# A change to a kernel

A Trainium2 kernel in raw Bass. Each change is traced through the code before it is run; then its result is given, and at the end why.

## The inputs

From the reference program:

~~~python
D_MODEL = 1024
BATCH = 1
SEQ = 2048
DEPTH = 1
DEC_BATCH = 8
DEC_SEQ = 4
PAST_LEN = 2048
PAGE_SIZE = 128
W_GROUP = D_MODEL // 4
D_MIX = 4 * W_GROUP
N_HEADS = 4
HEAD_DIM = W_GROUP // N_HEADS
N_IN_COLS = 9 * W_GROUP
CONV_A = 4
CONV_B = 3
RGLRU_C = 8.0
POOL_WINDOWS = (2, 4, 8, 16)
POOL_BUF = max(POOL_WINDOWS) - 1
POOL_GROUP = W_GROUP // len(POOL_WINDOWS)
D_FF = 4 * D_MODEL
Q_BLOCK = 128
SB_BIAS_INIT = -7.0
ALPHA = (2.0 * DEPTH) ** 0.25
BETA = (8.0 * DEPTH) ** -0.25
LN_EPS = 1e-5
kernel_name = "hybrid_parallel_heads_decode_step"
~~~

The reference program's inputs, by name, type and shape:

~~~text
x_prompt: float32 [1, 2048, 1024]
x_sample: float32 [8, 4, 1024]
cache_k: float32 [1, 160, 128, 4, 64]
cache_v: float32 [1, 160, 128, 4, 64]
state_rglru_h: float32 [1, 8, 256]
state_conv_a: float32 [1, 8, 3, 256]
state_conv_b: float32 [1, 8, 2, 256]
state_pool: float32 [1, 8, 15, 256]
page_table: int32 [8, 16]
ln_in_g: float32 [1024]
ln_in_b: float32 [1024]
w_in: float32 [1, 1024, 2304]
conv_a_w: float32 [1, 4, 256]
conv_a_b: float32 [1, 256]
lru_wa: float32 [1, 4, 64, 64]
lru_ba: float32 [1, 256]
lru_wx: float32 [1, 4, 64, 64]
lru_bx: float32 [1, 256]
lru_lambda: float32 [1, 256]
conv_b_w: float32 [1, 3, 256]
sb_bias: float32 [1, 4]
pool_w: float32 [1, 4, 64, 64]
pool_scale: float32 [1, 256]
w_out: float32 [1, 1024, 1024]
ln1_g: float32 [1, 1024]
ln1_b: float32 [1, 1024]
w_ff1: float32 [1, 1024, 4096]
w_ff2: float32 [1, 4096, 1024]
ln2_g: float32 [1, 1024]
ln2_b: float32 [1, 1024]
~~~

## The kernel

This version passes the check below. Parts that the changes do not touch are left out, as marked.

~~~python
from contextlib import ExitStack, contextmanager
import numpy as np
import concourse.bass as bass
from concourse import mybir
F32 = mybir.dt.float32
F32R = mybir.dt.float32r
I32 = mybir.dt.int32
ACT = mybir.ActivationFunctionType
ALU = mybir.AluOpType
P = 128
D = 1024
KT = D // P
SEQ = 2048
DECB, DECT = 8, 4
SMP = DECB * DECT
# ... lines 16 to 35 left out
HD = 64
NH = 4
PAGE = 128
NPG = 16
PAST = NPG * PAGE
# ... lines 41 to 44 left out
CHW = 512
# ... lines 46 to 50 left out
X_AT = 0
# ... lines 52 to 54 left out
BUFA, BUFB, BUFP = 3, 2, 15
WINDOWS = (2, 4, 8, 16)
XA, GA, XB, GB, GC, Q, K, V, XP = range(9)
ORDER = [(g, c) for g in (XA, GA, XB, GC, GB, XP, K, V, Q) for c in (0, 1)]
AT = {gc: n for n, gc in enumerate(ORDER)}
# ... lines 60 to 95 left out
def tile_at(n):
    kind, b, q, i = step_at(n)
    if kind == "out":
        return NC_IN + i
    if kind == "late":
        return AT[V, i]
    if kind == "up":
# ... lines 103 to 111 left out
CH = SEQ // CHW
SETS = [(c, h, a) for c in range(CH) for h in range(NH) for a in range(c, -1, -1)]
N_SETS, N_UNITS = len(SETS), 4 * len(SETS)
FIRST = [SETS.index((c, h, c)) for c in range(CH) for h in range(NH)]
# ... lines 116 to 122 stand in the diff
        SLOT_AT[base_of(_b) + 8 + _j] = ALONE + sum(SHARE[:_b]) + _j
ROWS2 = (1, 2, 4, 6)
STAT_AT = {base_of(b) + r: (b + 1, which) for b in range(NB - 1) for which, r in enumerate((65, 67))}
# ... lines 126 to 160 left out
def p_taus(j, half):
    tau = 2 * (j - 78) + half
    return [tau] if 0 <= tau < ALONE else []
V_AT_STEP = {78: 0, 81: 1, 83: 2}
V_AT_SLOT = {24: 3, 40: 4, 60: 5, 80: 6, 110: 7}
def v_made(h, a):
    return 2 * a + h // 2
def v_tiles_done(tau):
    return len(V_AT_STEP) + len([t for t in V_AT_SLOT if t < tau])
TOPS = [t for t in range(N_UNITS) if SETS[t // 4][0] == SETS[t // 4][2]]
def last_bank(half, m):
    if half == 0:
        return (N_P + N_STEPS - 3 + m) % 3
    return last_bank(0, m - 1) if m else 3
def unit(t):
    v, i = divmod(t, 4)
    c, h, a = SETS[v]
    return v, i, CHW if a < c else (i + 1) * P, a == c
def build(nc, x_all, w_all, pvec, lnp, rows2, gates_a, gates_x, poolw, sbh, sbr, masks, ident_d, ck, cv, ptab,
          st_h, st_a, st_b, st_p, y_out, kv_out, so_out):
    ctx = ExitStack()
    with ctx:
        def sb(name, shape, dt=F32, stack=ctx):
            return stack.enter_context(nc.sbuf_tensor(name, shape, dt))
        def sb_at(name, shape, dt, mod, stack=ctx):
            short = (mod - (nc.sbuf_base + 31) // 32 * 32) % LINES
            if short:
                sb(f"before_{name}", [P, short // 4], F32, stack)
            return sb(name, shape, dt, stack)
        def sem(name):
# ... lines 191 to 197 stand in the diff
        raw = sb("w_raw", [P, 2, KT * P])
        whl = [sb_at(f"w_hi_lo_{n}", [P, WT], F32R, W_AT[n]) for n in range(2)]
        pv = sb("pv", [P, 2, NPV])
# ... lines 201 to 203 left out
        bias_h = sb("bias_h", [P, NH + 1])
        nbias_h = sb("nbias_h", [P, NH + 1])
# ... lines 206 to 264 left out
        with ExitStack() as e:
            ah = sb_at("a_hi", [P, KT, BLK], F32R, X_AT, e)
# ... lines 267 to 271 left out
            hf = sb("h_full", [P, 2, BLK], F32, e)
            ptb = sb("ptb", [1, DECB * NPG], I32, e)
# ... lines 274 to 286 stand in the diff
                kqs = sb("qkv_sample", [P, 6, SMP], F32, e4)
                knw = sb("k_new_hi_lo", [P, 2, 2, SMP], F32R, e4)
                vnw = sb("v_new", [SMP, 2 * P], F32, e4)
                wnw = sb("w_new", [SMP, DECB, 16], F32, e4)
                sel = sb("row_pairs", [P, 2, 4, 8], F32, e4)
                ycs = sb("ycs", [P, 2, SMP], F32, e4)
                with ExitStack() as e5:
                    nS = sb("n_sample", [P, PAST + SMP + 1], F32, e5)
                    qw = sb_at("q_windows", [P, 2368], F32R, X_AT, e5)
                    zS = sb("z_sample", [P, CHW], F32, e5)
                    zlow = sb("z_low_part", [P, CHW], F32, e5)
# ... lines 298 to 302 left out
            wc = sb_at("w_hi_lo_c", [P, WT], F32R, W_AT[2], e)
# ... lines 304 to 307 left out
            ytm = sb("y_low_part", [HD, CHW], F32, e)
            ych = sb("y_head", [HD, CHW], F32, e)
# ... lines 310 to 368 left out
        s_sscan, s_ws, s_wsT, s_wsc = sem("sample_scan"), sem("w_sample_made"), sem("w_sample_transposed"), sem("wT_sample_copied")
        s_yzero, s_vac, s_yrow, s_ysel = sem("y_rows_zeroed"), sem("y_sample_summed"), sem("y_rows_copied"), sem("y_rows_paired")
# ... lines 371 to 381 stand in the diff
        s_yh, s_yl = sem("y_hi_made"), sem("y_lo_made")
        s_step, s_oev, s_ft = sem("step_done"), sem("outproj_evacuated"), sem("forward_transposed")
# ... lines 384 to 445 left out
        def _(sp):
            n_const = [0]
            def const(dst, src):
                sp.dma_start(dst, src).then_inc(s_const, 16)
# ... lines 450 to 454 left out
            def load_rows(b):
                if b >= 2:
                    sp.wait_ge(s_bt, (b - 1) * KT)
                for j in range(NR):
                    at = b * BLK + j * ROW
                    for first, last in ROW_PARTS:
                        sp.dma_start(x_rows(b)[first:last, j, :], x_all[at + first:at + last]).then_inc(
# ... lines 462 to 466 left out
            def store_stage(j):
                p, b = P_STEPS[j]
                g, c = PORD[p]
                dst = kv_out[2 * (g == V) + c] if g in (K, V) else proj_d[AT[g, c]]
                sp.wait_ge(s_ev1, j + 1)
                sp.dma_start(dst[:, b * BLK:(b + 1) * BLK], stage[:, j % STG, :]).then_inc(s_stg[j % STG], 16)
# ... lines 473 to 520 left out
            def load_q(w):
                c, h = divmod(w, NH)
                stored(Q, h // 2, c)
                rows = proj_d[AT[Q, h // 2], HD * (h % 2):HD * (h % 2) + HD, c * CHW:(c + 1) * CHW]
                if w:
                    sp.wait_ge(s_qlo, w)
                for half in range(2):
                    sp.dma_start(qst[HD * half:HD * half + HD, :], rows).then_inc(s_qin, 16)
            def load_k(v):
                c, h, a = SETS[v]
                stored(K, h // 2, a)
                rows = kv_out[h // 2, HD * (h % 2):HD * (h % 2) + HD, a * CHW:(a + 1) * CHW]
                if v:
                    sp.wait_ge(s_klo, v)
                for half in range(2):
                    sp.dma_start(kst[HD * half:HD * half + HD, :], rows).then_inc(s_kin2, 16)
            def load_v_rows(m):
# ... lines 538 to 558 stand in the diff
                if tau + 3 in V_AT_SLOT:
                    load_v_rows(V_AT_SLOT[tau + 3])
                if tau % 4 == 3 and tau // 4 < N_SETS:
# ... lines 562 to 566 left out
                if tau % 4 == 3 and (tau - 7) // 4 in FINAL:
                    w = FINAL.index((tau - 7) // 4)
                    c, h = divmod(w, NH)
                    sp.wait_ge(s_yc, w + 1)
                    sp.dma_start(y_d[4 + h // 2, HD * (h % 2):HD * (h % 2) + HD, c * CHW:(c + 1) * CHW], ych[:, :]).then_inc(s_yc_st, 16)
            def cols(b):
                return slice(b * BLK, (b + 1) * BLK)
# ... lines 574 to 595 left out
            def sample_inputs():
                sp.wait_ge(s_yc_st, 16 * CH * NH)
# ... lines 598 to 636 left out
            for n in range(N_STEPS):
# ... lines 638 to 645 left out
                if n - KT in (2, 3):
                    i = n - KT - 2
                    sp.wait_ge(s_lev, i + 1)
                    sp.dma_start(kv_out[2 + i, :, (NB - 1) * BLK:], stage[:, i, :]).then_inc(s_late, 16)
# ... lines 650 to 656 left out
                    store_row(b - 1, ROWS2.index(r - 1))
                if b < NB - 1:
                    if r == (20 if b < 3 else 28):
                        load_x1(b + 1)
                    if r == (40 if b < 3 else 50):
                        load_y(b + 1)
                    if r == 52:
                        load_y_attention(b + 1)
                if b == 3:
                    if r == 0:
                        sample_inputs()
                    if r == 51:
                        sp.wait_ge(s_yse, 4)
                        for c in range(2):
                            sp.dma_start(y_d[4 + c, :, SEQ:TOK], ycs[:, c, :]).then_inc(s_yst, 16)
            for j in range(NR):
                for half in range(2):
                    at = (NB - 1) * BLK + j * ROW
                    sp.wait_ge(s_row2, 2 * j + half + 1)
                    for first, last in ROW_PARTS:
                        sp.dma_start(y_out[at + first:at + last, half * 512:half * 512 + 512],
                                     nat3[first:last, j, half * 512:half * 512 + 512]).then_inc(s_out, 16)
            sp.wait_ge(s_out, 16 * NR * (NB - 1) + 64 * NR)
        @block.tensor
        def _(pe):
            def turn_back(b, k):
# ... lines 683 to 687 left out
                for j in range(NR):
                    ins = pe.transpose(PS[:, 4 + k % 4, j * ROW:(j + 1) * ROW], x_rows(b)[0:ROW, j, k * P:(k + 1) * P],
                                       ident[0:ROW, 0:ROW])
                ins.then_inc(s_bt, 1)
            def project(j, amid=(), turned=()):
# ... lines 693 to 695 left out
                    pe.wait_ge(s_ev1, j - 2)
                out = PS[:, j % 3, 0:BLK]
                for k in range(KT):
# ... lines 699 to 706 stand in the diff
                            turn_back(1, d)
                    w_h, w_l = w_at(wp_hi(p), k), w_at(wp_lo(p), k)
                    pe.matmul(out, w_h, x_hi(b)[:, k, :], start=(k == 0), stop=False)
# ... lines 710 to 750 left out
            def scores(t):
                v, i, w, top = unit(t)
                if i == 0:
                    pe.wait_ge(s_klo, v + 1)
                    if v in FIRST:
                        pe.wait_ge(s_qlo, FIRST.index(v) + 1)
                if t:
# ... lines 758 to 804 stand in the diff
                pe.wait_ge(s_kqs, 96)
                for hp in range(2):
                    ins = pe.transpose(PS[0:SMP, 4, hp * P:(hp + 1) * P], kqs[:, 4 + hp, :], ident[:, :])
                ins.then_inc(s_vnt, 1)
                pe.wait_ge(s_qw, 2 * NH)
                pe.wait_ge(s_kn, 1)
                pe.wait_ge(s_yc, CH * NH)
# ... lines 812 to 891 left out
            def free_bank(n):
                kind, b, q, i = step_at(n)
# ... lines 894 to 901 left out
            def dense(n, groups=range(KT)):
                kind, b, q, i = step_at(n)
# ... lines 904 to 1048 left out
        def _(act):
            own = Tally(act, s_act)
            def split_hi(p):
# ... lines 1052 to 1056 left out
                act.activation(halves(wp_hi(p)), raw_halves(p), ACT.Copy).then_inc(s_wh, 1)
            def norm(src, dst, j, col):
                act.activation(dst, src, ACT.Identity, bias=nmr[0:ROW, col:col + 1], scale=rstd[0:ROW, col:col + 1]).then_inc(s_nat, 1)
# ... lines 1060 to 1062 left out
            def block_norm(b):
                act.wait_ge(s_nmr, b + 1)
                for j, width in ((0, D), (2, D // 2)):
                    row = x_rows(b)[0:ROW, j, 0:width]
                    act.activation(row, row, ACT.Identity, bias=nmr[0:ROW, j:j + 1], scale=rstd[0:ROW, j:j + 1]).then_inc(s_nat, 2)
            def block_back(b, ks):
                for k in ks:
                    if k % 2 == 0:
                        act.wait_ge(s_bt, b * KT + k + 1)
                        place_free(act, s_xl, b, k)
                        act.activation(x_full(b, k), PS[:, 4 + k % 4, 0:BLK], ACT.Identity, bias=ln_gb[:, 1, k:k + 1],
                                       scale=ln_gb[:, 0, k:k + 1]).then_inc(s_xfa, 1)
# ... lines 1075 to 1077 left out
                    act.activation(x_hi(b)[:, k, :], x_full(b, k), ACT.Copy).then_inc(s_xh, 1)
            def put_out(j):
# ... lines 1080 to 1082 left out
                act.activation(stage[:, j % STG, :], PS[:, j % 3, 0:BLK], ACT.Copy).then_inc(s_ev1, 1)
# ... lines 1084 to 1111 left out
            def a_act(n):
# ... lines 1113 to 1116 left out
                act.activation(ar[:, :], PS[:, 6, 0:BLK], ACT.Sigmoid, bias=pv[:, c, PBA:PBA + 1]).then_inc(s_agev, 1)
                act.wait_ge(s_agp, 2 * n + 2)
                act.activation(ai[:, :], PS[:, 7, 0:BLK], ACT.Sigmoid, bias=pv[:, c, PBX:PBX + 1]).then_inc(s_agev, 1)
                wait_apart(act, s_agev, 2 * n + 1)
                act.activation(at[:, :], ar[:, :], ACT.Exp, scale=lam[:, c, 2:3])
                own.op(act.activation(ar[:, :], ar[:, :], ACT.Tanh, scale=lam[:, c, 7:8]))
# ... lines 1123 to 1125 left out
            def d_act(n):
# ... lines 1127 to 1129 left out
                act.activation(d6[:, :], PS[:, 5, 0:BLK], ACT.Copy, bias=0.0, scale=pv[:, n // NB, PSC:PSC + 1]).then_inc(s_dev, 1)
            def round_q(w):
                act.wait_ge(s_qin, 32 * (w + 1))
                if w >= 2:
                    act.wait_ge(s_z, 4 * FIRST[w - 1])
                act.activation(qs[:, w % 2, :], qst[:, :], ACT.Copy).then_inc(s_qhi, 1)
            def round_k(v):
                act.wait_ge(s_kin2, 32 * (v + 1))
# ... lines 1138 to 1146 stand in the diff
                act.wait_ge(s_z, t + 1)
# ... lines 1148 to 1183 stand in the diff
                if n >= N_STEPS:
                    return
                if n >= 3:
                    act.wait_ge(s_step, n - 2)
                act.wait_ge(s_raw[n % 2], 16 * (NC_IN // 2 + 1 + n // 2))
                act.activation(halves(w_hi(n)), raw_halves(n), ACT.Copy).then_inc(s_wh, 1)
            def hidden(n):
                kind, b, q, i = step_at(n)
# ... lines 1192 to 1201 left out
                act.activation(hh[:, i, :], hf[:, f % 2, :], ACT.Copy).then_inc(s_hh, 1)
            def late_out(i):
                act.wait_ge(s_step, KT + i + 1)
                act.activation(stage[:, i, :], PS[:, (N_P + KT + i) % 3, 0:BLK], ACT.Copy).then_inc(s_lev, 1)
            def split_y(b, g):
# ... lines 1207 to 1213 left out
                act.activation(ah[:, k:k + 2, :], yin[:, k:k + 2, :], ACT.Copy).then_inc(s_yh, 1)
# ... lines 1215 to 1218 left out
            def half_copies(done):
                for j in range(NR):
                    act.wait_ge(s_fh, done + j + 1)
                    act.activation(nat3[0:ROW, j, 0:512], PS[0:ROW, 4 + j, :], ACT.Copy).then_inc(s_fc, 1)
# ... lines 1223 to 1228 left out
            def norm1_square(b, o):
                act.wait_ge(s_del, KT * (b - 1) + o)
                act.activation(lspr[:, :] if o == 1 else lsq[:, :], ldev[:, :], ACT.Square,
                               scale=(o / (o + 1.0) if o < KT else KT) ** 0.5).then_inc(s_sq, 1)
            def norm1_hi(b, which):
                act.wait_ge(s_spr if which else s_sum, b)
                act.activation(lhl[:, 0, :], lspr[:, :] if which else lsum[:, :], ACT.Copy).then_inc(s_lhi, 1)
# ... lines 1236 to 1238 left out
            def norm1_x_hi(b, ks):
                for k in ks:
                    act.wait_ge(s_lny, (b - 1) * KT + k + 1)
                    act.activation(ah[:, k, :], xr[:, k, :], ACT.Identity, bias=ln_gb[:, 3, k:k + 1]).then_inc(s_xh, 1)
            def norm1_x_whole(b, ks):
                for k in ks:
                    act.wait_ge(s_xl, (NB + b) * KT + k + 1)
                    act.activation(xr[:, k, :], xr[:, k, :], ACT.Identity, bias=ln_gb[:, 3, k:k + 1]).then_inc(s_xfin, 1)
            def norm1_back(ks):
                for k in ks:
                    if k % 2 == 0:
                        act.wait_ge(s_bt, NB * KT + k + 1)
                        act.activation(xr[:, k, :], PS[:, 4 + k % 4, 0:BLK], ACT.Identity, bias=ln_gb[:, 3, k:k + 1],
                                       scale=ln_gb[:, 2, k:k + 1]).then_inc(s_xfa, 1)
# ... lines 1253 to 1255 left out
                    act.activation(ah[:, k, :], xr[:, k, :], ACT.Copy).then_inc(s_xh, 1)
            def norm2_std(b, j):
                row_std(NR * (b + 1) + j)
            def z_low(e):
# ... lines 1260 to 1268 left out
                act.activation(zlow[HD * half:HD * half + HD, 0:w], PS[HD - HD * half:P - HD * half, 3, at_:at_ + w], ACT.Copy).then_inc(s_zlow, 1)
            def sample_sigmoids(c):
# ... lines 1271 to 1274 left out
                act.activation(nS[:, cols], zS[:, 0:w], ACT.Sigmoid, bias=nbias_h[:, NH:NH + 1], scale=-HD ** -0.5).then_inc(s_sns, 1)
            def pages_hi(u):
# ... lines 1277 to 1280 left out
                act.activation(ghl[:, u % 2, 0, :], src, ACT.Copy).then_inc(s_ghi, 1)
            def sample_w_copy(k):
# ... lines 1283 to 1286 left out
                act.activation(wsp[:, t:t + 4, :, :].rearrange("p j b r -> p (j b r)"), PS[:, 4 + 2 * (k % 2), :], ACT.Copy).then_inc(s_wsc, 1)
            def sample_rows(b):
                four, g = divmod(b, 4)
                rows = slice(32 * g, 32 * g + 16)
                act.wait_ge(s_vac, four + 1)
                act.wait_ge(s_yzero, 1)
                act.activation(yrow[rows, four, :], PS[rows, 3 + 3 * four, 0:2 * P], ACT.Copy).then_inc(s_yrow, 1)
            def sample(r):
                if r == K_AT - 1:
                    act.wait_ge(s_vnt, 1)
                    act.activation(vnw[:, :], PS[0:SMP, 4, 0:2 * P], ACT.Copy).then_inc(s_vnw, 1)
# ... lines 1298 to 1313 left out
            for j in range((NB - 1) * GRP, N_P):
                if j == NB * GRP:
                    act.wait_ge(s_const, CONST_ALL)
                    act.wait_ge(s_lam, 1)
                    own.up(act.activation(lam[:, :, 1], lam[:, :, 0], ACT.Exp, scale=-1.0))
# ... lines 1319 to 1321 left out
                if j == FIN_AT + 7:
                    round_q(0)
                    round_k(0)
# ... lines 1325 to 1332 stand in the diff
                if j in SPLIT:
                    split_hi(SPLIT[j])
# ... lines 1335 to 1342 left out
            for n in range(N_STEPS + 1):
                b, r = divmod(n - PRE, STEPS_B)
# ... lines 1345 to 1359 left out
                if n == KT - 3:
                    act.wait_ge(s_yl, 4)
                    half_copies(0)
                    act.activation(std[0:ROW, :], ident[0:ROW, 0:NR], ACT.Sqrt).then_inc(s_root, 1)
# ... lines 1364 to 1393 left out
        def _(dve):
            own = Tally(dve, s_dve)
            def split_lo(p):
                dve.wait_ge(s_wh, p + 1)
                dve.tensor_tensor(halves(wp_lo(p)), raw_halves(p), halves(wp_hi(p)).bitcast(F32), ALU.subtract).then_inc(s_wl, 1)
            def block_var(b):
# ... lines 1400 to 1416 left out
                dve.tensor_scalar(var[0:ROW, :], mv[0:ROW, :, 1], EPS, None, ALU.add).then_inc(s_ve, 1)
            def block_nmr(b):
# ... lines 1419 to 1426 left out
                for j, start in ((1, 0), (2, D // 2), (3, 0)):
                    row = x_rows(b)[0:ROW, j, start:D]
                    dve.tensor_scalar(row, row, rstd[0:ROW, j:j + 1], nmr[0:ROW, j:j + 1], ALU.mult, ALU.add).then_inc(s_natv, 1)
            def block_back(b, ks):
                for k in ks:
                    if k % 2:
                        dve.wait_ge(s_bt, b * KT + k + 1)
                        place_free(dve, s_xh, b, k)
                        dve.tensor_scalar(x_full(b, k), PS[:, 4 + k % 4, 0:BLK], ln_gb[:, 0, k:k + 1], ln_gb[:, 1, k:k + 1],
                                          ALU.mult, ALU.add).then_inc(s_xfd, 1)
# ... lines 1437 to 1519 left out
            def a_rest(n):
# ... lines 1521 to 1527 left out
                first = ah_[:, (n + 1) % 2, BLK - 1:BLK] if b else 0.0
# ... lines 1529 to 1540 left out
            def b_mix(n):
# ... lines 1542 to 1544 left out
                first = 0 if b else BUFB
# ... lines 1546 to 1558 left out
            def d_mix(n):
# ... lines 1560 to 1585 left out
                for rows, t in ((low, d1), (high, d2)):
                    own.up(dve.scalar_tensor_tensor(out=d5[rows, 0:n0], in0=t[rows, BUFP:BUFP + n0], scalar=pv[rows, c, PINV:PINV + 1],
                                                    in1=x[rows, BUFP:BUFP + n0], op0=ALU.mult, op1=ALU.subtract))
                    if b == NB - 1:
                        own.up(dve.scalar_tensor_tensor(out=d5[rows, n0:BLK].rearrange("p (b t) -> p b t", b=DECB),
                                                        in0=ext_at(t, BUFP)[rows][:, :, BUFP:], scalar=pv[rows, c, PINV:PINV + 1],
                                                        in1=ext_at(x, BUFP)[rows][:, :, BUFP:], op0=ALU.mult, op1=ALU.subtract))
                own.sync()
                if b == 0:
                    for rows, t in ((low, d1), (high, d2)):
                        own.up(dve.tensor_tensor(d5[rows, 0:16], t[rows, BUFP:BUFP + 16], mask[rows, DECT + 16 * c:DECT + 16 * c + 16],
                                                 ALU.mult))
                    own.sync()
                    op(dve.tensor_tensor(d5[:, 0:16], d5[:, 0:16], x[:, BUFP:BUFP + 16], ALU.subtract))
                dve.sem_inc(s_dmean, 1)
            def round_q(w):
                dve.wait_ge(s_qhi, w + 1)
                dve.tensor_tensor(qs[HD:P, w % 2, :], qst[HD:P, :], qs[HD:P, w % 2, :].bitcast(F32), ALU.subtract).then_inc(s_qlo, 1)
# ... lines 1604 to 1613 stand in the diff
                dve.wait_ge(s_car, t + 1)
                if top:
                    dve.wait_ge(s_masked, 2 * TOPS.index(t) + 2)
                n_t = nP[:, t % 5, :]
                dve.tensor_tensor_scan(rev(n_t[:, 0:w]), rev(n_t[:, 0:w]), rev(n_t[:, 0:w]), n_t[:, w:w + 1], ALU.mult,
                                       ALU.bypass).then_inc(s_scan2, 1)
            def mult(t):
# ... lines 1621 to 1648 stand in the diff
                if n >= N_STEPS:
                    return
                dve.wait_ge(s_wh, n + (NC_IN + 1))
                dve.tensor_tensor(halves(w_lo(n)), raw_halves(n), halves(w_hi(n)).bitcast(F32), ALU.subtract).then_inc(s_wl, 1)
            def result(n):
                kind, b, q, o = step_at(n)
                dve.wait_ge(s_step, n + 1)
                ps = PS[:, (N_P + n) % 3, 0:BLK]
                if kind == "out":
                    if o == 0:
                        dve.wait_ge(s_x1in, 16 * (b + 1))
                    dve.scalar_tensor_tensor(out=xr[:, o, :], in0=xr[:, o, :], scalar=ALPHA, in1=ps, op0=ALU.mult,
                                             op1=ALU.add).then_inc(s_oev, 1)
                elif q == 0:
# ... lines 1663 to 1666 left out
                    dve.scalar_tensor_tensor(out=acc[:, o, :], in0=xr[:, o, :], scalar=ALPHA, in1=ps, op0=ALU.mult,
                                             op1=ALU.add).then_inc(s_fev, 1)
                else:
                    dve.tensor_tensor(acc[:, o, :], acc[:, o, :], ps, ALU.add).then_inc(s_fev, 1)
            def hidden_lo(n):
                kind, b, q, i = step_at(n)
                f = b * FT + q * KT + i
                dve.wait_ge(s_hh, f + 1)
                dve.tensor_tensor(hl[:, i, :], hf[:, f % 2, :], hh[:, i, :].bitcast(F32), ALU.subtract).then_inc(s_hl, 1)
            def split_y(b, g):
                k = KORD[2 * g]
                dve.wait_ge(s_yh, b * 4 + g + 1)
                dve.tensor_tensor(al[:, k:k + 2, :], yin[:, k:k + 2, :], ah[:, k:k + 2, :].bitcast(F32), ALU.subtract).then_inc(s_yl, 1)
            def row_var(e):
# ... lines 1681 to 1687 left out
                dve.tensor_scalar(var[0:ROW, j:j + 1], mv[0:ROW, j, 1:2], EPS, None, ALU.add).then_inc(s_ve, 1)
# ... lines 1689 to 1692 left out
            def half_stats(done):
                for j in range(NR):
                    dve.wait_ge(s_fc, done + j + 1)
                    own.up(dve.bn_stats(bn[0:ROW, j, 0, :], nat3[0:ROW, j, 0:512]))
            def half_rstd(e):
# ... lines 1698 to 1704 left out
                dve.tensor_scalar(var[0:ROW, :], mv[0:ROW, :, 1], EPS, None, ALU.add).then_inc(s_ve, NR)
# ... lines 1706 to 1711 left out
            def norm1_halves():
                half_rstd(0)
                half_nmr(0)
                for j in range(NR):
                    row = nat3[0:ROW, j, 0:512]
                    dve.tensor_scalar(row, row, rstd[0:ROW, j:j + 1], nmr[0:ROW, j:j + 1], ALU.mult, ALU.add).then_inc(s_natd, 1)
            def token_half(half, m):
                cols = slice(2 * ROW * half, 2 * ROW * half + 2 * ROW)
                dve.wait_ge(s_hstep, 3 * half + m + 1)
                dve.tensor_tensor(acc[:, KT - 3 + m, cols], acc[:, KT - 3 + m, cols], PS[:, last_bank(half, m), cols],
                                  ALU.add).then_inc(s_hev, 1)
            def last_rows(js, between):
# ... lines 1724 to 1732 left out
                dve.tensor_scalar(var[0:ROW, two], mv[0:ROW, two, 1], EPS, None, ALU.add).then_inc(s_ve, 2)
# ... lines 1734 to 1744 left out
                for j in js:
                    for half in range(2):
                        row = nat3[0:ROW, j, half * 512:half * 512 + 512]
                        dve.scalar_tensor_tensor(out=row, in0=row, scalar=rstd[0:ROW, j:j + 1],
                                                 in1=gb2[0:ROW, 1, half * 512:half * 512 + 512], op0=ALU.mult,
                                                 op1=ALU.add).then_inc(s_row2, 1)
# ... lines 1751 to 1800 left out
            def norm1_back(ks):
                for k in ks:
                    if k % 2:
                        dve.wait_ge(s_bt, NB * KT + k + 1)
                        dve.tensor_scalar(xr[:, k, :], PS[:, 4 + k % 4, 0:BLK], ln_gb[:, 2, k:k + 1], ln_gb[:, 3, k:k + 1],
                                          ALU.mult, ALU.add).then_inc(s_xfd, 1)
                for k in ks:
                    dve.wait_ge(s_xh, NB * KT + k + 1)
                    dve.tensor_tensor(al[:, k, :], xr[:, k, :], ah[:, k, :].bitcast(F32), ALU.subtract).then_inc(s_xl, 1)
            def norm2_row(b, j):
# ... lines 1811 to 1819 left out
                dve.scalar_tensor_tensor(out=row, in0=row, scalar=rstd[0:ROW, j:j + 1], in1=gb2[0:ROW, 1, :], op0=ALU.mult,
                                         op1=ALU.add).then_inc(s_row, 1)
            def sample_new(part):
                if part == 0:
                    dve.wait_ge(s_kqs, 96)
                def window(half, h, part):
                    rows = slice(HD * (h % 2), HD * (h % 2) + HD)
                    a = (2 * 4 * half + h // 2) * P + h * DECT + HD * (half ^ part)
                    return qw[rows, a:a + 4 * 272].rearrange("p (b s) -> p b s", s=272)[:, :, 0:DECT]
                def q_rows(half, h):
                    rows = slice(HD * (h % 2), HD * (h % 2) + HD)
# ... lines 1831 to 1837 left out
                if part == 2:
                    for half in range(2):
                        for h in range(NH):
                            dve.tensor_tensor(window(half, h, 1), q_rows(half, h), window(half, h, 0).bitcast(F32), ALU.subtract).then_inc(s_qw, 1)
                    op(dve.tensor_copy(knw[:, 0, :, :], kqs[:, 2:4, :]))
                    dve.tensor_tensor(knw[:, 1, :, :], kqs[:, 2:4, :], knw[:, 0, :, :].bitcast(F32), ALU.subtract).then_inc(s_kn, 1)
                    ones = ident[:, :].rearrange("p (b h q s) -> p h q b s", b=4, h=2, q=2)
                    own.up(dve.tensor_copy(sel[:, :, :, :], ones[:, 0]))
            def z_add(e):
                half = e % 2
                rows = slice(HD * half, HD * half + HD)
# ... lines 1849 to 1853 left out
                dve.tensor_tensor(zS[rows, 0:w], zlow[rows, 0:w], PS[rows, 3, at_:at_ + w], ALU.add).then_inc(s_zadd, 1)
            def pages_lo(u):
                dve.wait_ge(s_ghi, u + 1)
                src = PS[:, 4 + 2 * (u % 2):6 + 2 * (u % 2), :].rearrange("p a b -> p (a b)")
                dve.tensor_tensor(ghl[:, u % 2, 1, :], src, ghl[:, u % 2, 0, :].bitcast(F32), ALU.subtract).then_inc(s_glo, 1)
            def sample_scan(k):
                dve.wait_ge(s_sns, 5)
                first, last = (3 - k) * CHW, (4 - k) * CHW if k else PAST + SMP
# ... lines 1862 to 1871 left out
                dve.tensor_tensor(sS[:, first:last], sS[:, first:last], nS[:, first + 1:last + 1], ALU.mult).then_inc(s_ws, 1)
            def sample_result():
                dve.wait_ge(s_ysel, 2)
                for h in range(NH):
                    rows = slice(HD * (h % 2), HD * (h % 2) + HD)
                    src = PS[rows, 5, 64 * (h // 2):64 * (h // 2) + DECB * 8].rearrange("p (b s) -> p b s", s=8)
                    src = src[:, :, DECT * (h % 2):DECT * (h % 2) + DECT]
                    dve.tensor_copy(ycs[rows, h // 2, :].rearrange("p (b t) -> p b t", b=DECB), src).then_inc(s_yse, 1)
# ... lines 1880 to 1894 left out
            for j in range(NB * GRP + 1, N_P):
# ... lines 1896 to 1908 left out
                if j == FIN_AT + 7:
                    round_q(0)
# ... lines 1911 to 1917 stand in the diff
                        attention(tau)
                    if half == 0 and 0 <= j - 1 - Y_AT < 3:
# ... lines 1920 to 1922 left out
            for n in range(N_STEPS + 1):
                tau = SLOT_AT.get(n, -1)
                b, r = divmod(n - PRE, STEPS_B)
# ... lines 1926 to 1931 left out
                if 1 <= tau < N_UNITS + 1:
# ... lines 1933 to 1986 left out
        def _(pool):
            pool.wait_ge(s_wl, 1)
            pool.wait_ge(s_wh, 2)
            pool.tensor_tensor(halves(wp_lo(1)), raw_halves(1), halves(wp_hi(1)).bitcast(F32), ALU.subtract).then_inc(s_wl, 1)
# ... lines 1991 to 2008 left out
            def with_halo(dst, g, c, b, halo, sem):
                n0 = LASTW if b == NB - 1 else BLK
                pool.dma_start(dst[:, 0 if b else halo:halo + n0], proj_d[AT[g, c], :, span(b, halo)]).then_inc(sem, 16)
# ... lines 2012 to 2067 left out
            for t in range(N_UNITS):
                v, i, w, top = unit(t)
# ... lines 2070 to 2153 left out
~~~

## The check

Each version is built for the chip and then run in the instruction-level simulator with its race detector on. The run must end, and the outputs must be finite and agree with the reference within bounds. A version can fail by a data race, a semaphore race, a deadlock, NaN or inf, wrong values, a read of memory that it has not written, or a refusal by the build. The simulator fills memory that was never written with NaN and refuses most reads of bytes that still belong to an earlier tile. The race detector takes semaphore waits and drains, with what follows from them, as order. Queue order serves between TensorE's matmuls and transposes, except in the row-tile case below; on another engine it does not order a compute instruction's write after an earlier compute instruction's read, whatever the distance. It also counts as data races, when nothing orders them, two engines on one PSUM bank and 32-partition quadrant, reads included; two matmuls from different row tiles of one tiling mode into one bank and quadrant; and two Pool instructions in which different Q7 cores both read or both write the same 16 partitions, the cores being counted from each operand's start partition. A wait on an engine's compute instruction covers its earlier compute instructions. Most reads of SBUF or PSUM bytes last written under another tensor's name are refused, padding included.

## Change 1, to the kernel above

~~~diff
--- before.py
+++ after.py
@@ -116,7 +116,7 @@
 FINAL = [SETS.index((c, h, 0)) for c in range(CH) for h in range(NH)]
 ALONE = 20
 SLOTS = N_UNITS + 4
-SHARE = (50, 50, SLOTS - ALONE - 100)
+SHARE = (46, 52, SLOTS - ALONE - 98)
 SLOT_AT = {}
 for _b, _n in enumerate(SHARE):
     for _j in range(_n):
@@ -191,7 +191,7 @@
             return ctx.enter_context(nc.semaphore(name))
         proj_d = nc.dram_tensor("proj_scratch", (NC_IN, P, TOK), F32, kind="Internal").ap()
         x1_d = nc.dram_tensor("x1_scratch", (KT, P, TOK), F32, kind="Internal").ap()
-        vt_d = nc.dram_tensor("v_scratch", (CH, 2, P, 2, 4 * P), F32, kind="Internal").ap()
+        vt_d = nc.dram_tensor("v_scratch", (CH, NH, 32, CHW // 32, HD), F32, kind="Internal").ap()
         y_d = nc.dram_tensor("mixed_scratch", (KT, P, TOK), F32, kind="Internal").ap()
         PS = ctx.enter_context(nc.psum_tensor("PS", [P, 8, 512], F32))
         ident = sb("ident", [P, P])
@@ -274,13 +274,12 @@
             sb("behind_ptb", [P, 2 * BLK - P], F32, e)
             with ExitStack() as e4:
                 khl = sb("k_hi_lo", [P, 2, 2, CHW], F32R, e4)
-                vmk = sb("v_made", [P, 2, 4, P], F32R, e4)
-                vhl = sb("v_hi_lo", [P, 4, P], F32R, e4)
+                vmk = sb("v_made", [P, 2, CHW], F32, e4)
+                vq = sb("v_quarters", [P, CHW // 32, HD], F32, e4)
                 qs = sb("q_hi_lo", [P, 2, CHW], F32R, e4)
                 nP = sb("n_prompt", [P, 5, CHW + 1], F32, e4)
                 sP = sb("s_prompt", [P, 3, CHW], F32, e4)
-                wth = sb_at("wT_hi", [P, 4, CHW], F32R, X_AT, e4)
-                wtl = sb("wT_lo", [P, 4, CHW], F32R, e4)
+                wt = sb("w_turned", [P, 2, 4, CHW // 32, 32], F32, e4)
             with ExitStack() as e4:
                 ghl = sb("pages_hi_lo", [P, 2, 2, 4 * 2 * P], F32R, e4)
                 sS = sb("s_sample", [P, PAST + SMP], F32, e4)
@@ -371,11 +370,11 @@
         s_yse, s_yst = sem("yc_sample_made"), sem("yc_stored")
         s_qin, s_qhi, s_qlo = sem("q_in"), sem("q_hi_made"), sem("q_lo_made")
         s_kin2, s_khi, s_klo = sem("k_in"), sem("k_hi_made"), sem("k_lo_made")
-        s_vin2, s_vtr, s_vhi, s_vlo = sem("v_in"), sem("v_transposed"), sem("v_hi_made"), sem("v_lo_made")
+        s_vin2, s_vtr = sem("v_in"), sem("v_turned")
         s_vts, s_vin3 = sem("v_tile_stored"), sem("v_tile_in")
         s_z, s_sn, s_car, s_scan2, s_w = sem("z_done"), sem("sn_made"), sem("carry_set"), sem("scan_made"), sem("w_made")
         s_masked = sem("diagonal_masked")
-        s_tr, s_wth, s_wtl, s_av = sem("w_transposed"), sem("wT_hi_made"), sem("wT_lo_made"), sem("av_done")
+        s_wt, s_av = sem("w_turned"), sem("av_done")
         s_ylow, s_yc, s_yc_st = sem("y_low_made"), sem("y_head_made"), sem("y_head_stored")
         s_yin, s_yin2, s_x1in = sem("y_in"), sem("y_attention_in"), sem("x1_in")
         s_afree = sem("a_pair_used")
@@ -538,21 +537,23 @@
                 a, pair = divmod(m, 2)
                 stored(V, pair, a)
                 if m:
-                    sp.wait_ge(s_vts, 16 * m)
+                    sp.wait_ge(s_vtr, m)
                 if a == CH - 1:
                     sp.wait_ge(s_late, 32)
-                rows = vmk[:, 0, :, :].rearrange("p j c -> p (j c)").bitcast(F32)
-                sp.dma_start(rows, kv_out[2 + pair, :, a * CHW:(a + 1) * CHW]).then_inc(s_vin2, 16)
+                sp.dma_start(vmk[:, 0, :], kv_out[2 + pair, :, a * CHW:(a + 1) * CHW]).then_inc(s_vin2, 16)
             def store_v_tile(m):
-                sp.wait_ge(s_vlo, m + 1)
-                tile = vmk[:, :, :, :].rearrange("p h j c -> p (h j c)").bitcast(F32)
-                sp.dma_start(vt_d[m // 2, m % 2].rearrange("p h c -> p (h c)"), tile).then_inc(s_vts, 16)
+                a, pair = divmod(m, 2)
+                sp.wait_ge(s_vtr, m + 1)
+                for r in range(4):
+                    dst = vt_d[a, 2 * pair + r // 2, :, :, 32 * (r % 2):32 * (r % 2) + 32]
+                    sp.dma_start(dst, vmk[32 * r:32 * r + 32, 1, :].rearrange("p (k d) -> p k d", d=32)).then_inc(s_vts, 16)
             def load_v(v):
                 c, h, a = SETS[v]
-                sp.wait_ge(s_vts, 16 * (v_made(h, a) + 1))
+                sp.wait_ge(s_vts, 64 * (v_made(h, a) + 1))
                 if v:
                     sp.wait_ge(s_av, v)
-                sp.dma_start(vhl[:, :, :].rearrange("p j c -> p (j c)").bitcast(F32), vt_d[a, h // 2, :, h % 2]).then_inc(s_vin3, 16)
+                for quarter in range(4):
+                    sp.dma_start(vq[32 * quarter:32 * quarter + 32, :, :], vt_d[a, h]).then_inc(s_vin3, 16)
             def attention(tau):
                 if tau - 1 in V_AT_SLOT:
                     store_v_tile(V_AT_SLOT[tau - 1])
@@ -699,8 +700,6 @@
                     if p == 0:
                         pe.wait_ge(s_xl, b * KT + k + 1)
                     if k == KT // 2:
-                        if j in V_AT_STEP:
-                            turn_v(V_AT_STEP[j])
                         for tau in amid:
                             attention(tau)
                         for d in turned:
@@ -758,47 +757,31 @@
                     pe.wait_ge(s_sn, t)
                 c, h, a = SETS[v]
                 q = qs[:, (c * NH + h) % 2, i * P:(i + 1) * P]
-                pe.matmul(PS[:, 6, 0:w], q, khl[:, v % 2, 0, 0:w], start=True, stop=False)
-                pe.matmul(PS[:, 6, 0:w], q, khl[:, v % 2, 1, 0:w], start=False, stop=True).then_inc(s_z, 1)
-            def turn(t):
-                v, i, w, top = unit(t)
-                pe.wait_ge(s_w, t + 1)
-                if t >= 2:
-                    pe.wait_ge(s_wtl, t - 1)
-                for j in range(w // P):
-                    ins = pe.transpose(PS[:, 5 + 2 * (t % 2), j * P:(j + 1) * P], sP[:, t % 3, j * P:(j + 1) * P], ident[:, :])
-                ins.then_inc(s_tr, 1)
-            def turn_v(m):
-                pe.wait_ge(s_vin2, 16 * (m + 1))
-                if m:
-                    pe.wait_ge(s_vlo, m)
-                for j in range(4):
-                    ins = pe.transpose(PS[:, 4, j * P:(j + 1) * P], vmk[:, 0, j, :].bitcast(F32), ident[:, :])
-                ins.then_inc(s_vtr, 1)
+                pe.matmul(PS[:, 7, 0:w], q, khl[:, v % 2, 0, 0:w], start=True, stop=False)
+                pe.matmul(PS[:, 7, 0:w], q, khl[:, v % 2, 1, 0:w], start=False, stop=True).then_inc(s_z, 1)
             def weigh(v):
                 c, h, a = SETS[v]
-                pe.wait_ge(s_vin3, 16 * (v + 1))
-                pe.wait_ge(s_wtl, 4 * v + 4)
+                pe.wait_ge(s_vin3, 64 * (v + 1))
+                pe.wait_ge(s_wt, 4 * v + 4)
                 if v in FIRST and v:
                     pe.wait_ge(s_yc, FIRST.index(v))
-                for j in range(4):
-                    first = j * P if a == c else 0
-                    pe.matmul(PS[:, 3, first:CHW], vhl[:, j, :], wth[:, j, first:CHW], start=(a == c and j == 0), stop=False)
-                    ins = pe.matmul(PS[:, 3, first:CHW], vhl[:, j, :], wtl[:, j, first:CHW], start=False, stop=(a == 0 and j == 3))
+                for k in range(0, CHW // 32, 2):
+                    first = k // 4 if a == c else 0
+                    for quarter in range(4):
+                        rows = slice(32 * quarter, 32 * quarter + 32)
+                        for side in range(2):
+                            ins = pe.matmul(PS[HD * side:HD * side + HD, 3 + quarter, first * 32:P], vq[rows, k + side, :],
+                                            wt[rows, v % 2, first:4, k + side, :], start=(a == c and k == 0),
+                                            stop=(a == 0 and k == CHW // 32 - 2))
                 ins.then_inc(s_av, 1)
             def attention(tau):
                 if tau < N_UNITS:
                     scores(tau)
-                if 2 <= tau < N_UNITS + 2:
-                    turn(tau - 2)
-                if tau in V_AT_SLOT:
-                    turn_v(V_AT_SLOT[tau])
                 if tau % 4 == 2 and 0 <= (tau - 6) // 4 < N_SETS:
                     weigh((tau - 6) // 4)
             def attention_paused(done):
                 pe.wait_ge(s_sn, min(done, N_UNITS))
-                pe.wait_ge(s_wtl, min(done - 2, N_UNITS))
-                pe.wait_ge(s_vlo, v_tiles_done(done))
+                pe.wait_ge(s_yc, len([v for v in FINAL if 4 * v + 7 < done]))
             def q_window(b, hp):
                 return qw[:, (2 * b + hp) * P:(2 * b + hp + 1) * P]
             def sample_new():
@@ -1138,9 +1121,6 @@
                 if v >= 2:
                     act.wait_ge(s_z, 4 * (v - 1))
                 act.activation(khl[:, v % 2, 0, :], kst[:, :], ACT.Copy).then_inc(s_khi, 1)
-            def round_v(m):
-                act.wait_ge(s_vtr, m + 1)
-                act.activation(vmk[:, :, :, 0:HD], PS[:, 4, :].rearrange("p (j h d) -> p h j d", h=2, d=HD), ACT.Copy).then_inc(s_vhi, 1)
             def sigmoids(t):
                 v, i, w, top = unit(t)
                 c, h, a = SETS[v]
@@ -1148,36 +1128,24 @@
                 if t == 0:
                     act.wait_ge(s_pst, P_AT[NC_IN - 1, 1] + 1)
                 if t >= 3:
-                    act.wait_ge(s_tr, t - 2)
-                act.activation(sP[:, t % 3, 0:w], PS[:, 6, 0:w], ACT.Sigmoid, scale=HD ** -0.5, bias=bias_h[:, h:h + 1])
+                    act.wait_ge(s_wt, t - 2)
+                act.activation(sP[:, t % 3, 0:w], PS[:, 7, 0:w], ACT.Sigmoid, scale=HD ** -0.5, bias=bias_h[:, h:h + 1])
                 if t >= 5:
                     act.wait_ge(s_w, t - 4)
                     act.wait_ge(s_car, t)
-                act.activation(nP[:, t % 5, 0:w], PS[:, 6, 0:w], ACT.Sigmoid, scale=-HD ** -0.5, bias=nbias_h[:, h:h + 1]).then_inc(s_sn, 1)
-            def round_w(t):
-                v, i, w, top = unit(t)
-                act.wait_ge(s_tr, t + 1)
-                if i == 0 and v:
-                    act.wait_ge(s_av, v)
-                nj = w // P
-                act.activation(wth[:, 0:nj, i * P:(i + 1) * P], PS[:, 5 + 2 * (t % 2), 0:w].rearrange("p (j q) -> p j q", q=P),
-                               ACT.Copy).then_inc(s_wth, 1)
+                act.activation(nP[:, t % 5, 0:w], PS[:, 7, 0:w], ACT.Sigmoid, scale=-HD ** -0.5, bias=nbias_h[:, h:h + 1]).then_inc(s_sn, 1)
             def low_part(w):
                 act.wait_ge(s_av, FINAL[w] + 1)
                 if w:
                     act.wait_ge(s_yc, w)
-                act.activation(ytm[:, :], PS[HD:P, 3, :], ACT.Copy).then_inc(s_ylow, 1)
+                act.activation(ytm[:, :].rearrange("p (i a q) -> p a i q", a=4, q=32), PS[HD:P, 3:7, 0:P].rearrange("p a (i q) -> p a i q", q=32), ACT.Copy).then_inc(s_ylow, 1)
             def attention(tau):
-                if 2 <= tau < N_UNITS + 2:
-                    round_w(tau - 2)
                 if tau < N_UNITS:
                     sigmoids(tau)
                 if tau % 4 == 1 and (tau + 3) // 4 in FIRST:
                     round_q(FIRST.index((tau + 3) // 4))
                 if tau % 4 == 2 and (tau + 2) // 4 < N_SETS:
                     round_k((tau + 2) // 4)
-                if tau in V_AT_SLOT:
-                    round_v(V_AT_SLOT[tau])
                 if tau % 4 == 2 and (tau - 6) // 4 in FINAL:
                     low_part(FINAL.index((tau - 6) // 4))
             def hi_ahead(n):
@@ -1325,8 +1293,6 @@
                     act.activation(std[0:ROW, :], ident[0:ROW, 0:NR], ACT.Sigmoid).then_inc(s_root, 1)
                     wait_apart(act, s_root, 2)
                 for half in range(2):
-                    if half and j in V_AT_STEP:
-                        round_v(V_AT_STEP[j])
                     for tau in p_taus(j, half):
                         attention(tau)
                 put_out(j)
@@ -1604,10 +1570,11 @@
             def round_k(v):
                 dve.wait_ge(s_khi, v + 1)
                 dve.tensor_tensor(khl[:, v % 2, 1, :], kst[:, :], khl[:, v % 2, 0, :].bitcast(F32), ALU.subtract).then_inc(s_klo, 1)
-            def round_v(m):
-                dve.wait_ge(s_vhi, m + 1)
-                dve.tensor_tensor(vmk[:, :, :, HD:P], PS[:, 4, :].rearrange("p (j h d) -> p h j d", h=2, d=HD),
-                                  vmk[:, :, :, 0:HD].bitcast(F32), ALU.subtract).then_inc(s_vlo, 1)
+            def turn_v(m):
+                dve.wait_ge(s_vin2, 16 * (m + 1))
+                if m:
+                    dve.wait_ge(s_vts, 64 * m)
+                dve.transpose(vmk[:, 1, :], vmk[:, 0, :]).then_inc(s_vtr, 1)
             def scan(t):
                 v, i, w, top = unit(t)
                 dve.wait_ge(s_sn, t + 1)
@@ -1621,28 +1588,29 @@
                 v, i, w, top = unit(t)
                 dve.wait_ge(s_scan2, t + 1)
                 dve.tensor_tensor(sP[:, t % 3, 0:w], sP[:, t % 3, 0:w], nP[:, t % 5, 1:w + 1], ALU.mult).then_inc(s_w, 1)
-            def round_w(t):
+            def turn(t):
                 v, i, w, top = unit(t)
-                dve.wait_ge(s_wth, t + 1)
-                nj = w // P
-                dve.tensor_tensor(wtl[:, 0:nj, i * P:(i + 1) * P], PS[:, 5 + 2 * (t % 2), 0:w].rearrange("p (j q) -> p j q", q=P),
-                                  wth[:, 0:nj, i * P:(i + 1) * P].bitcast(F32), ALU.subtract).then_inc(s_wtl, 1)
+                dve.wait_ge(s_w, t + 1)
+                if i == 0 and v >= 2:
+                    dve.wait_ge(s_av, v - 1)
+                dve.transpose(wt[:, v % 2, i, 0:w // 32, :].rearrange("p k q -> p (k q)"), sP[:, t % 3, 0:w]).then_inc(s_wt, 1)
             def head(w):
                 dve.wait_ge(s_ylow, w + 1)
                 if w:
                     dve.wait_ge(s_yc_st, 16 * w)
-                dve.tensor_tensor(ych[:, :], ytm[:, :], PS[0:HD, 3, :], ALU.add).then_inc(s_yc, 1)
+                dve.tensor_tensor(*(t.rearrange("p (i a q) -> p a i q", a=4, q=32) for t in (ych[:, :], ytm[:, :])),
+                                  PS[0:HD, 3:7, 0:P].rearrange("p a (i q) -> p a i q", q=32), ALU.add).then_inc(s_yc, 1)
             def attention(tau):
                 if 1 <= tau < N_UNITS + 1:
                     mult(tau - 1)
                 if 2 <= tau < N_UNITS + 2:
-                    round_w(tau - 2)
+                    turn(tau - 2)
                 if tau % 4 == 1 and (tau + 3) // 4 in FIRST:
                     round_q(FIRST.index((tau + 3) // 4))
                 if tau % 4 == 2 and (tau + 2) // 4 < N_SETS:
                     round_k((tau + 2) // 4)
                 if tau in V_AT_SLOT:
-                    round_v(V_AT_SLOT[tau])
+                    turn_v(V_AT_SLOT[tau])
                 if tau % 4 == 3 and (tau - 7) // 4 in FINAL:
                     head(FINAL.index((tau - 7) // 4))
             def lo_ahead(n):
@@ -1911,7 +1879,7 @@
                     round_k(0)
                 for half in range(2):
                     if half and j in V_AT_STEP:
-                        round_v(V_AT_STEP[j])
+                        turn_v(V_AT_STEP[j])
                     for tau in p_taus(j, half):
                         if tau:
                             scan(tau - 1)
~~~

### Trace

1. The diff in order.
- SHARE goes from (50, 50, 44) to (46, 52, 46).
- vt_d is reshaped per head.
- vmk, vq and wt become F32 and replace vhl, wth and wtl.
- s_vhi, s_vlo, s_tr, s_wth and s_wtl go; s_vtr is now incremented by DVE, and s_wt is new.
- SP: load_v_rows waits on s_vtr, the tile store is four DMAs (64), load_v is four DMAs (64).
- PE: turn and turn_v go, scores moves to bank 7, weigh writes banks 3 to 6 with 32-row tiles, attention_paused waits on s_yc.
- ACT: round_v and round_w go, and low_part reads banks 3:7.
- DVE: turn_v and turn are 32x32 transposes, and head reads banks 3:7.

2. Is the V layout right? A DVE transpose gives independent 32x32 blocks, per the Trainium skill's VectorE page. So `vmk[32r+kk, 1, 32k+dd]` holds channel 32r+dd of key 32k+kk. The store puts rows 32r..32r+31 at head `2 * pair + r // 2`, columns `32 * (r % 2)`. r=3, pair 1 gives head 3, d 32..63. vt_d[a, h] is [32, 16, 64], keyed (kk, k, d), and vq repeats it on four quarters. The layout is consistent.

3. Is the weight layout right? sP holds query on partition and key on free. turn gives `wt[32*quarter+kk, v%2, i, k, q]` = weight of query 128i+32*quarter+q for key 32k+kk. weigh multiplies `vq[rows, k + side, :]` (32x64) by `wt[rows, v % 2, first:4, k + side, :]`, N=(4-first)*32. For k=0, N=128. For k=14 on the diagonal, first=3, N=32, output columns 96..127. Unit i writes blocks below 4(i+1), so block 14 is read only at i=3. No unwritten byte is read. Output column 32i+q in bank 3+quarter maps back through "(i a q)" in ytm and ych. Even and odd blocks land on partitions 0-63 and 64-127, and head adds them. The values agree.

4. Do row tiles collide in PSUM? Quarter q writes only bank 3+q, so different row tiles have different banks. The two sides occupy different quadrants. `start=(a == c and k == 0)` covers all 128 columns on each side and clears only its own quadrants. Nothing is wrong there. Operands start on partitions 0/32/64/96 and output on 0/64, matching the tile positions; both matmul inputs are F32.

5. Buffer reuse. sP[t%3] at unit t waits `s_wt, t - 2`, which covers the turn of t-3. wt[v%2] waits `s_av, v - 1`, which covers set v-2. vq waits s_av v. vmk[:,0] reload m waits s_vtr m, and vmk[:,1] rewrite m waits s_vts 64m, the full total of all earlier stores. Loads wait 64(v_made+1) at least. If store m+1's parts are in flight, could a count of 64(m+1) be met early? turn_v(m+1) already waited 64(m+1) before store m+1 could begin, so no.

6. Bank 7 for z: scores waits s_sn t, after both sigmoids. Banks 3 to 6 are re-opened only after `s_yc, FIRST.index(v)`, and head follows s_ylow, so both readers are done.

7. Partial sums now live in banks 3 to 6, while norm code uses `4 + k % 4` in the pauses. Do pauses fall on head ends? FINAL = 0,1,2,3,5,7,9,11,14,17,20,23,27,31,35,39. Pauses with slots still to come are at done = 20, 66, 118. At 20, the last weigh was tau 18, v=3, head at tau 19. At 66 it was tau 62, v=14, head at 63; v=15 waits for tau 66. At 118 it was tau 114, v=27, head at 115; v=28 is tau 118. All are head ends, and attention_paused counts 4, 9 and 13 heads. This is what SHARE was altered for.

8. What else depends on where slots fall? `SLOT_AT[base_of(_b) + 8 + _j]`. Taking base_of(b) as r=0 of block b (its definition is left out, but ROWS2 is tested as `r - 1` against the same offsets), slots begin at r=8. Block 0: taus 20..65 at r 8..53. Block 1: 66..117 at r 8..59. Block 2: 118..163 at r 8..53. Before, block 2 held 120..163 at r 8..51. The stats at r=65 and 67 stay clear of all.

9. SP has `if r == 52: load_y_attention(b + 1)`, unchanged. The old last slot was r=51, directly before it; the new last one is r=53. What does block 2's load need? TOK=2080 and NB=5 give BLK=416, so cols(3) = 1248..1663. Chunk 3 begins at 1536, so all four heads of c=3 are needed, the last being v=39.

10. Who writes v=39's output? SP's attention stores it at `tau % 4 == 3 and (tau - 7) // 4 in FINAL`: (163-7)//4 = 39, tau 163, which is now r=53. DVE's head(39) is also tau 163. SP runs in program order: at r=52 it reaches the load of y_d[4:6, cols(3)], whose data is complete only when s_yc_st reaches 16*16=256. At that point SP has issued the stores of 15 heads, at most 240. The 16th store is one slot later on the same queue. A wait for 256 there can never be met, and SP stops. ACT and DVE then starve for the weights that SP loads behind it and PE for the y tiles of the out step.

11. Do blocks 0 and 1 escape? Block 0 loads 416..831, chunk 1, v=11, tau 51 at r=39. Block 1 loads 832..1247, chunk 2, v=23, tau 99 at r=41. Both are before 52. Only block 2 is hit.

12. The wait inside load_y_attention (574 to 595) and the exact SP call of attention (650 to 656) are left out. If the wait were missing or short, the load would read y_d before its write, which also fails. It escapes only if SP runs slots ahead of the step number, and nothing printed shows that: tau 163's store waits for s_yc 16, from DVE's same slot.

13. Remaining: V tiles. Tile 7 at slot 110 is used by v=32 or later (c=3, h=2), weighed from tau 134. Tile 3 at slot 24 is used at v=8, tau 38. Both are in time. SBUF shrinks in that scope.

14. Weighing. The arithmetic, bank assignment and pauses close. The slot shift of the third share past r=52 is the open fault: SP is forecast to wait at block 2 for a head whose store stands behind that wait. The doubt is in the unseen lines alone.

Verdict before the run: it deadlocks (chance of passing: 36 in 100).

### Result

The version deadlocked.

~~~text
DeadlockException: Deadlock detected!
simulate(): machine quiescent with 48 timeline(s) still parked — deadlock:
  core 0 I-1437: parked on SemWait { wait: SyncWait { sync_type: semaphore, id: 205, ant_name: Some("y_head_stored"), wait_mode: sem_ge_imm, wait_value: Some(256), wait_reg: None }, receive_overhead_ns: 0 }
  core 0 I-15189: parked on SemWait { wait: SyncWait { sync_type: semaphore, id: 211, ant_name: Some("y_lo_made"), wait_mode: sem_ge_imm, wait_value: Some(13), wait_reg: None }, receive_overhead_ns: 29 }
~~~

## Trying a fix

Steps 9 and 10 found this fault: the parked wait on y_head_stored for 256 counts 16 stores of 16, while the last head's store belongs to tau 163, after r == 52. The y_lo_made wait for 13, block 3's first split, is likely only starved behind it.

~~~diff
--- before.py
+++ after.py
@@ -571,4 +571,6 @@
                     sp.wait_ge(s_yc, w + 1)
                     sp.dma_start(y_d[4 + h // 2, HD * (h % 2):HD * (h % 2) + HD, c * CHW:(c + 1) * CHW], ych[:, :]).then_inc(s_yc_st, 16)
+                if tau == SLOTS - 1:
+                    load_y_attention(3)
             def cols(b):
                 return slice(b * BLK, (b + 1) * BLK)
@@ -662,5 +664,5 @@
                     if r == (40 if b < 3 else 50):
                         load_y(b + 1)
-                    if r == 52:
+                    if r == 52 and b != 2:
                         load_y_attention(b + 1)
                 if b == 3:
~~~

The load for block 3 now follows the sixteenth head store in the same SP call, so 256 is reachable; the other blocks keep r == 52. Each block is still loaded once, and no semaphore total or SBUF size changes. The risk is a left-out split of the attention rows that stands before r = 53 on ACT or DVE, or a race in the new transposes and row tiles that the deadlock hid. That leaves the odds slightly favourable. Chance of passing: 60 in 100.

The patched version passed the check.

The run confirms that the load for block 3 completes once it stands behind the last head's store; no chip ran it. The patch cures the fault and keeps all of the change, giving up only the load's earlier place ahead of that last slot. It ties the load to the last slot by `tau == SLOTS - 1`, and to block 3 by number. A fixed step past block 2's last slot would be another place. `and b != 2` was not tested alone.

## Why change 1 failed

The deciding rule comes from the code and the message: an in-order queue cannot meet a wait whose increment it issues later. In the starting kernel the third share of 44 slots, ending at r=51, protected `if r == 52:`. A chip would hang too: the debugging page of the Trainium skill names unsatisfiable semaphore waits as a cause of hangs. That was not run.

The trace in hindsight. The forecast was right, and steps 8 to 10 decided it. `sample_inputs` also waits for 256, but at block 3, `r == 0`, behind the last head's store. The message together with the pass of the patched version therefore settles step 12's doubt about the left-out wait, and bears out the order of the calls. Both agree with step 8's assumed `base_of`, which is still not printed and on which the patch does not depend. Step 13's "SBUF shrinks in that scope" has no support: the named tensors grow from 4096+2048+16384 = 22528 to 4096+4096+16384 = 24576 bytes per partition, and the padding that `sb_at` put before `wth` is not printed. The patched version, with the same layouts and banks, bears out steps 2 to 7 for the check.

To carry over. When a change moves work among numbered steps of an in-order queue, recompute the last step used and compare it with every fixed step number at which that queue, or another queue that the work depends on, waits for that work's result.
